# A change to a kernel

A Trainium2 kernel in raw Bass. Each change is traced through the code before it is run; then its result is given, and at the end why.

## The inputs

From the reference program:

~~~python
D_MODEL = 1024
BATCH = 1
SEQ = 512
DEPTH = 2
DEC_BATCH = 8
DEC_SEQ = 4
PAST_LEN = 256
PAGE_SIZE = 128
N_EVEN = (DEPTH + 1) // 2
N_ODD = DEPTH // 2
A_WIDTH = D_MODEL // 4
A_KERNEL = 3
DIL_GROUPS = ((128, 1), (512, 4), (2048, 16))
N_GROUPS_B = len(DIL_GROUPS)
HEADS_PER_GROUP = 4
HEAD_DIM = 64
B_QKV = N_GROUPS_B * HEADS_PER_GROUP * HEAD_DIM
B_OUT = HEADS_PER_GROUP * HEAD_DIM
IN_COLS = 3 * A_WIDTH + 3 * B_QKV
MIX_OUT = A_WIDTH + B_OUT
C_WIDTH = D_MODEL
C_KERNEL = 31
N_EXPERT_GROUPS = 4
EXPERTS_PER_GROUP = 8
N_EXPERTS = N_EXPERT_GROUPS * EXPERTS_PER_GROUP
TOP_K_IN_GROUP = 2
D_EXPERT = D_MODEL // 4
RMS_EPS = 1e-6
LN_EPS = 1e-5
NEG_INF = -1e30
kernel_name = "hybrid_shortconv_dilated_conformer_hmoe_step"
~~~

The reference program's inputs, by name, type and shape:

~~~text
x_prompt: float32 [1, 512, 1024]
x_sample: float32 [8, 4, 1024]
state_shortconv: float32 [1, 8, 2, 256]
cache_kv_w128: float32 [1, 8, 128, 2, 4, 64]
cache_kv_w512: float32 [1, 8, 256, 2, 4, 64]
cache_kv_w2048: float32 [1, 8, 256, 2, 4, 64]
state_conformer: float32 [1, 8, 30, 1024]
g_mix: float32 [2, 1024]
g_ffn: float32 [2, 1024]
g_final: float32 [1024]
w_in: float32 [1, 1024, 3072]
conv_a_w: float32 [1, 3, 256]
w_out: float32 [1, 512, 1024]
w_pw1: float32 [1, 1024, 2048]
b_pw1: float32 [1, 2048]
dw_w: float32 [1, 31, 1024]
dw_b: float32 [1, 1024]
ln_g: float32 [1, 1024]
ln_b: float32 [1, 1024]
w_pw2: float32 [1, 1024, 1024]
b_pw2: float32 [1, 1024]
w_router_group: float32 [2, 1024, 4]
b_router_group: float32 [2, 4]
w_router_expert: float32 [2, 1024, 32]
b_router_expert: float32 [2, 32]
w_gate: float32 [2, 32, 1024, 256]
w_up: float32 [2, 32, 1024, 256]
w_down: float32 [2, 32, 256, 1024]
~~~

## The kernel

This version passes the check below. Parts that the changes do not touch are left out, as marked.

~~~python
from contextlib import ExitStack
import concourse.bass as bass
import numpy as np
from concourse import mybir
F32 = mybir.dt.float32
BF16 = mybir.dt.bfloat16
I32 = mybir.dt.int32
ALU = mybir.AluOpType
ACT = mybir.ActivationFunctionType
AX = mybir.AxisListType
P = 128
D = 1024
KD = D // P
SEQ = 512
DEC_B, DEC_T = 8, 4
SAMPLES = DEC_B * DEC_T
TOK = SEQ + SAMPLES
TILES = 5
HALF = TOK // 2
ROWS = [P, P, P, P, SAMPLES]
GROUPS = 3
HD = 64
SCALE = HD ** -0.5
NEG = -1e30
EXPERTS = 32
EGROUPS = 4
JOB = 64
ASSIGNED = 2 * TOK
MORE = (ASSIGNED - 1) // JOB
SLOT = 6144
SLOTS = 4
MSLOTS = SLOTS + 2
PIECE = 1024
CK = 31
PE_CONV = (1, 4, 6, 7)
DVE_CONV = tuple(c for c in range(KD) if c not in PE_CONV)
PW1_SLOT = (2, 3, 0, 1)
LN_PART = ((256, TOK), (0, 256))
PW2_ORDER = (4, 2, 3, 0, 1)
PART_AT = (2, 5, 7)
DVE_TAPS = (((0, 1, 17),), ((0, 17, 31),), ((2, 1, 25),), ((2, 25, 31), (3, 1, 10)), ((3, 10, 25),),
            ((3, 25, 31), (5, 1, 19)), ((5, 19, 31),), ())
UP = SEQ + CK - 1
US = DEC_T + CK - 1
KEYS = [128, 256, 64]
KOFF = [0, 128, 384]
CACHED = 448
KV = 2 * CACHED + 4 * 256
C_ID, C_TRI, C_MEAN = 0, 128, 256
C_SM = 384
C_SMALL = C_SM + CACHED + 3 * SAMPLES
C_IOTAP, C_THR, C_VALID, C_SEL = C_SMALL, C_SMALL + 32, C_SMALL + 40, C_SMALL + 45
C_ROW, C_JOB, C_CODE, C_HALF = C_SEL + 36, C_SEL + 100, C_SEL + 148, C_SEL + 158
C_E64, C_MOD, C_END = C_JOB, C_HALF + 1, C_HALF + 5
JOBS = EXPERTS + MORE
SKIP = 4096
C_FOLD = C_SM + 512
V_GAIN = 0
V_GPK = 32
V_BP1, V_DWB, V_LNG, V_LNB, V_CA, V_DW = 48, 64, 72, 80, 88, 94
V_RB = V_DW + KD * CK
V_RW = V_RB + 72
V_END = V_RW + 2 * KD * 64
A_HT = 0
A_QK = A_HT + KD * TOK
A_V = A_QK + 12 * TOK
A_GB = A_V + TILES * 768
A_U = A_GB + 2 * TOK
A_YT = A_U + 2 * 514 + 2 * 48
A_AIN = A_YT + 2 * TOK
A_XN0 = A_QK
A_SC = 1408
A_PT = A_SC + 2 * 512
A_ST = A_PT + 2 * 512
A_NB = A_ST + 64
A_PTC = 0
A_PTN = A_PTC + 512
A_OS = A_PTN + 384
R_QBD = KV * 2
R_PS = R_QBD + 1536
BATCHES = [(kind, u, 2 * c + hh) for c in range(2) for kind in range(2) for u in range(2) for hh in range(2)]
B_U = KD * TOK
B_US = B_U + KD * UP
B_C = B_US + KD * DEC_B * US
B_SIG = B_C + KD * TOK
B_WIN = B_SIG + 2 * TOK
B_STD = B_WIN + SAMPLES * CK
B_ROW = B_STD + TOK
M_XN = 0
M_HT = TILES * D
M_W = 0
M_R = 2 * SLOT
M_ROW = M_R + 2560
M_JOB = M_ROW + 10 * JOB
M_G = 2 * SLOT
M_XT = M_G + 3 * D
M_SG = M_XT + D
M_ACT = M_SG + P
M_AT = M_ACT + 2 * P
M_Y = M_AT + P
M_EX = M_Y + 3 * 512
M_EXT = M_EX + D
M_GF = 2 * SLOT - D
ARENA = max(B_ROW + D, A_YT + 4 * TOK, M_EXT + 512)
def program(nc, x_in, w_mix0, kv_in, w_out, w_pw1, w_pw2, w_moe, smalls, consts, masks, rows, st_a, st_c,
            y_out, k_out, v_out, ua_p_out, ua_s_out, uc_p_out, uc_s_out):
    ctx = ExitStack()
    with ctx:
        def sb(name, shape, dt=F32):
            return ctx.enter_context(nc.sbuf_tensor(name, shape, dt))
        def sem(name):
            return ctx.enter_context(nc.semaphore(name))
        xn_dram = nc.dram_tensor("normed_rows", (TOK, D), F32, kind="Internal").ap()
        ys_dram = nc.dram_tensor("expert_outputs", (4 * TOK, 512), F32, kind="Internal").ap()
        spare_dram = nc.dram_tensor("spare_rows", (JOB, 32), F32, kind="Internal").ap()
        ring = sb("ring", [P, SLOTS, SLOT])
        X = sb("X", [P, TILES, D])
        cst = sb("cst", [P, C_END])
        sv = sb("sv", [P, V_END])
        ar = sb("ar", [P, ARENA])
        stat = sb("stat", [P, 3, 8])
        vec = sb("vec", [P, 64])
        mb = sb("mb", [P, P + 512], BF16)
        eps = sb("eps", [P, 2])
        cw = sb("cw", [P, TILES, 2])
        ix = sb("ix", [P, TILES, 2], I32)
        tb = sb("tb", [P, JOBS], I32)
        ixg = sb("ixg", [P, 3], I32)
        ixe = sb("ixe", [P, 1], I32)
        ixy = sb("ixy", [P, 4], I32)
        tg = mb[:, 0:4 * MORE + 2].bitcast(I32)
        jt = sb("jt", [1, 2 * EXPERTS], I32)
        psum = ctx.enter_context(nc.psum_tensor("psum", [P, 8, 512], F32))
        def view(off, n, pat=None, parts=P, **dims):
            a = ar[0:parts, off:off + n]
            return a.rearrange(pat, **dims) if pat else a
        ident = cst[:, C_ID:C_ID + P]
        mean_of = cst[:, C_MEAN:C_MEAN + P]
        def bcast(ap, shape):
            return ap.to_broadcast(shape)
        x_in_done = [sem(f"x_in_done_{i}") for i in range(TILES)]
# ... lines 142 to 159 left out
        turned = sem("turned")
# ... lines 161 to 228 left out
                self.jobs = sem("jobs")
# ... lines 230 to 233 left out
                self.seen = sem("seen")
                self.rows_in = [sem(f"rows_in_{v}") for v in range(3)]
                self.rows_turned = sem("rows_turned")
                self.rows_kept = sem("rows_kept")
# ... lines 238 to 264 left out
        moe, ex = Moe(), [Further(0), Further(1)]
# ... lines 266 to 292 left out
        sg = view(M_SG, P)
        av = [view(M_ACT + P * b, P) for b in range(2)]
        aT = view(M_AT, P)
        yj = [view(M_Y + 512 * b, 512) for b in range(3)]
        yg = [ring[:, i, 4096:4096 + 2 * D] for i in range(4)] + [view(M_G, 2 * D)]
        xe = view(M_EX, D, parts=JOB)
        xeT = view(M_EXT, 512, "p (k t) -> p k t", k=KD)
        ye = cst[:, C_SM:C_SM + 512]
        sge, ave, aTe = (view(M_EXT + P * b, P) for b in range(3))
        def slot(u):
            return ring[:, u, :] if u < SLOTS else view(M_W + SLOT * (u - SLOTS), SLOT)
        def pieces(u):
            return slot(u).rearrange("p (c x) -> p c x", x=PIECE)
        def loads_before(n, u):
            return n * len(range(u, EXPERTS, MSLOTS))
        def over_experts(eng, body):
            body(0, True, MSLOTS)
            with eng.Fori(1, EXPERTS // MSLOTS) as it:
                body(it, False, MSLOTS)
            body(EXPERTS // MSLOTS, False, EXPERTS % MSLOTS)
        def later(first, u):
            return not first or u > 0
        def hT_of(call):
            return view(M_HT if call % 2 else A_HT, KD * TOK, "p (k t) -> p k t", k=KD)
        def xn_of(call):
            o = (A_XN0, M_XN, A_XN0, M_XN, M_HT)[call]
            return view(o, TILES * D, "p (i c) -> p i c", i=TILES)
        def wait_residual(eng, call, s, i):
            if call == 0:
                eng.wait_ge(x_in_done[i], 16)
            else:
                eng.wait_ge(x_updated, TILES * (call - 1) + s + 1)
        def tiles_of(call):
            return list(enumerate(PW2_ORDER if call == 3 else (4, 0, 1, 2, 3) if call % 2 else range(TILES)))
        def turn_bank(call, s, h):
            return 6 + h if call % 2 else (2 * s + h) % 4
        def diags(n):
            o = 4096 + CK * 32 * (n % 2)
            return ring[:, n // 2, o:o + CK * 32].rearrange("p (j c) -> p j c", j=CK)
        parts = ring[:, 2, 4096:6144].rearrange("p (i t) -> p i t", i=4)
        fold = cst[:, C_FOLD:C_FOLD + 32]
        def wait_conv(eng, k):
            eng.wait_ge(sconv_kept, k + 1)
            if k in PE_CONV:
                eng.wait_ge(pe_conv_kept, PE_CONV.index(k) + 1)
            else:
                eng.wait_ge(conv_done, k + 1 - sum(c < k for c in PE_CONV))
        def kt_of(b):
            return ring[:, b // 3, KV * (b % 3):KV * (b % 3) + 2 * CACHED].rearrange("p (r t) -> p r t", r=2)
        def v_of(b):
            o = KV * (b % 3) + 2 * CACHED
            return ring[:, b // 3, o:o + 1024].rearrange("p (t c) -> p t c", t=4)
        VT = [(P, 0), (P, 1), (P, 1), (64, 2)]
        def spans(n):
            kind, u, _ = BATCHES[n]
            ends = (P, 3 * P) if kind == 0 and u == 0 else (2 * P, 4 * P)
            return [(2 * u, 0, ends[0]), (2 * u + 1, ends[0], ends[1])]
        @block.sync
        def _(sp):
            sp.dma_start(cst[:, :], consts).then_inc(consts_in, 16)
            sp.dma_start(sv[:, :], smalls).then_inc(smalls_in, 16)
            for i in range(3):
                sp.wait_ge(x_in_done[i], 16)
# ... lines 356 to 366 left out
            def experts(n):
# ... lines 368 to 381 left out
                for u in range(SLOTS, MSLOTS):
                    sp.dma_start(pieces(u), w_moe[n, u].rearrange("c p x -> p c x")).then_inc(moe.w_in[u], 16)
                def weights(it, jobs):
                    for u in range(jobs):
                        sp.wait_ge(moe.down_done, MSLOTS * it + (EXPERTS * n + u + 1 - MSLOTS))
                        sp.sem_inc(moe.seen, 1)
                        b = (u - 2) % MSLOTS
                        sp.wait_ge(moe.w_in[b], 16 * it + 16 * (loads_before(n, b) + (u >= 2)))
                        sp.dma_start(pieces(u), w_moe[n, bass.ds(MSLOTS * it + u, 1), :, :, :].rearrange(
                            "a c p x -> p (a c) x")).then_inc(moe.w_in[u], 16)
# ... lines 392 to 394 left out
            def fetch(n):
                sp.wait_ge(moe.all_out, n + 1)
                for i in range(TILES):
                    src = ys_dram.rearrange("(t q) c -> t (q c)", q=4)[P * i:P * i + ROWS[i], :]
                    sp.dma_start(yg[i][0:ROWS[i], :], src).then_inc(moe.fetched[i], 16)
# ... lines 400 to 421 left out
        def _(pool):
# ... lines 423 to 445 left out
            def experts(n):
                pool.dma_start(spare_dram, cst[0:JOB, C_FOLD:C_FOLD + 32]).then_inc(ex[n].out, 16)
                pool.wait_ge(moe.places, n + 1)
                nc.gpsimd.memset(xg[0], 0.0).then_inc(moe.rows_clear, 1)
                pool.wait_ge(moe.jobs, n + 1)
                nc.gpsimd.memset(xg[1], 0.0).then_inc(moe.rows_clear, 1)
                pool.wait_ge(moe.tokens, 4 * n + 4)
                nc.gpsimd.memset(xg[2], 0.0).then_inc(moe.rows_clear, 1)
                pool.wait_ge(moe.xn_out, 16 * TILES * (n + 1))
                def rows_of(pair, u, first=False):
                    v = (u // 2) % 3
                    if not first:
                        pool.wait_ge(moe.rows_turned, pair + (16 * n - 2))
                    else:
                        pool.wait_ge(moe.rows_clear, 3 * n + v + 1)
                    nc.gpsimd.tensor_copy(ixg[:, v:v + 1], tg[:, bass.ds(pair, 1)]).then_inc(moe.ix_ready, 1)
                    pool.wait_ge(moe.ix_ready, pair + (16 * n + 1))
                    pool.sem_inc(moe.seen, 1)
                    pool.indirect_dma_start(xg[v], None, xn_dram, bass.IndirectOffsetOnAxis(ixg[:, v:v + 1], 0),
                                            bounds_check=TOK - 1, oob_is_err=False).then_inc(moe.rows_in[v], 16)
                def chunk_rows(chunk):
                    pool.wait_ge(ex[n].turned, chunk + 1)
                    o = nc.s_assert_within(chunk + MORE, MORE, 2 * MORE,
                                           skip_runtime_bounds_check_because="at most MORE chunks and one empty")
                    nc.gpsimd.tensor_copy(ixe[0:JOB, 0:1], tg[0:JOB, bass.ds(o, 1)]).then_inc(ex[n].ix, 1)
                    pool.wait_ge(ex[n].ix, chunk + 1)
                    pool.sem_inc(moe.seen, 1)
                    pool.indirect_dma_start(xe, None, xn_dram, bass.IndirectOffsetOnAxis(ixe[0:JOB, 0:1], 0),
                                            bounds_check=TOK - 1, oob_is_err=False).then_inc(ex[n].rows, 16)
                def chunk_out(chunk):
                    pool.wait_ge(ex[n].kept, chunk + 2)
                    o = nc.s_assert_within(chunk + EXPERTS, EXPERTS, JOBS - 1,
                                           skip_runtime_bounds_check_because="at most MORE chunks")
                    nc.gpsimd.tensor_copy(ixy[:, 3:4], tb[:, bass.ds(o, 1)]).then_inc(ex[n].iy, 1)
                    pool.wait_ge(ex[n].iy, chunk + 1)
                    pool.sem_inc(moe.seen, 1)
                    pool.indirect_dma_start(ys_dram, bass.IndirectOffsetOnAxis(ixy[:, 3:4], 0), ye, None,
                                            bounds_check=4 * TOK - 1, oob_is_err=False).then_inc(ex[n].out, 16)
                def further(it, u):
                    def count(what):
                        return pool.value_load(jt[0:1, bass.ds(MSLOTS * it + (EXPERTS * what + u), 1)],
                                               min_val=0, max_val=MORE)
                    chunks = count(0)
                    with pool.If(chunks > 0):
                        before = count(1)
                        with pool.Fori(0, chunks) as c:
                            chunk_rows(before + c + 1)
                            chunk_out(before + c)
                def outputs(it, u):
                    b = u % 3
                    pool.wait_ge(moe.y_kept, MSLOTS * it + (EXPERTS * n + u + 1))
                    nc.gpsimd.tensor_copy(ixy[:, b:b + 1], tb[:, bass.ds(MSLOTS * it + u, 1)]).then_inc(moe.iy_ready, 1)
                    pool.wait_ge(moe.iy_ready, MSLOTS * it + (EXPERTS * n + u + 1))
                    pool.sem_inc(moe.seen, 1)
                    pool.indirect_dma_start(ys_dram, bass.IndirectOffsetOnAxis(ixy[:, b:b + 1], 0), yj[b], None,
                                            bounds_check=4 * TOK - 1, oob_is_err=False).then_inc(moe.y_out[b], 16)
                def body(it, gathers, jobs=MSLOTS):
                    for u in range(jobs):
                        if u % 2 == 0 and gathers:
                            rows_of(3 * it + (u // 2 + 4), u + 8)
                        further(it, u)
                        outputs(it, u)
                for v in range(3):
                    rows_of(v, 2 * v, True)
                nc.gpsimd.memset(xe, 0.0).then_inc(pool_link, 1)
                pool.wait_ge(pool_link, 3 + 2 * n)
                nc.gpsimd.tensor_copy(ixe[0:JOB, 0:1], tg[0:JOB, MORE:MORE + 1]).then_inc(ex[n].ix, 1)
                pool.wait_ge(ex[n].turned, 1)
                pool.wait_ge(ex[n].ix, 1)
                pool.indirect_dma_start(xe, None, xn_dram, bass.IndirectOffsetOnAxis(ixe[0:JOB, 0:1], 0),
                                        bounds_check=TOK - 1, oob_is_err=False).then_inc(ex[n].rows, 16)
                rows_of(3, 6)
                with pool.Fori(0, 4) as it:
                    body(it, True)
                body(4, False)
                body(5, False, EXPERTS % MSLOTS)
            experts(0)
            pool.wait_ge(hT_ready, 30)
            nc.gpsimd.memset(cu[:, :, 0:CK - 1], 0.0).then_inc(pool_link, 1)
            def make_diags(n):
                o = V_DW + CK * PE_CONV[n]
                nc.gpsimd.tensor_tensor(diags(n), bcast(fold[:, None, :], [P, CK, 32]),
                                        bcast(sv[:, o:o + CK][:, :, None], [P, CK, 32]), ALU.mult
                                        ).then_inc(diag_made, 1)
# ... lines 530 to 549 left out
        def _(act):
# ... lines 551 to 553 left out
            def link(ins):
                links[0] += 1
                ins.then_inc(act_link, 1)
                act.wait_ge(act_link, links[0])
# ... lines 558 to 644 left out
            def experts(n):
# ... lines 646 to 653 left out
                act.sem_inc(ex[n].kept, 1)
                act.wait_ge(moe.jobs, n + 1)
                def silu(it, u, first):
                    act.wait_ge(moe.gu_done, MSLOTS * it + (EXPERTS * n + u + 1))
                    if not first or u:
                        act.wait_ge(moe.act_ready, MSLOTS * it + (EXPERTS * n + u))
                    nc.scalar.activation(sg, psum[:, u % 2, 0:P], ACT.Silu).then_inc(moe.sg_ready, 1)
                def keep_y(it, u, first):
                    b = u % 3
                    act.wait_ge(moe.down_done, MSLOTS * it + (EXPERTS * n + u + 1))
                    if not first or u >= 3:
                        act.wait_ge(moe.y_out[b], 32 * it + 16 * (n * len(range(b, EXPERTS, 3)) + u // 3))
                    nc.scalar.activation(yj[b], psum[:, 4 + u % 2, :], ACT.Copy).then_inc(moe.y_kept, 1)
                def further(it, u):
                    def count(what):
                        return act.value_load(jt[0:1, bass.ds(MSLOTS * it + (EXPERTS * what + u), 1)],
                                                min_val=0, max_val=MORE)
                    chunks = count(0)
                    with act.If(chunks > 0):
                        before = count(1)
                        with act.Fori(0, chunks) as c:
                            act.wait_ge(ex[n].gu, before + c + 1)
                            nc.scalar.activation(sge, psum[:, 6, 0:P], ACT.Silu).then_inc(ex[n].sg, 1)
                            act.wait_ge(ex[n].out, 16 * (before + c) + 16)
                            act.sem_inc(moe.seen, 1)
                            act.wait_ge(ex[n].down, before + c + 1)
                            nc.scalar.activation(ye, psum[:, 6, :], ACT.Copy).then_inc(ex[n].kept, 1)
                def finish(it, u, first):
                    further(it, u)
                    keep_y(it, u, first)
                def body(it, first, jobs):
                    for u in range(jobs):
                        silu(it, u, first)
                        if later(first, u):
                            finish(it, u - 1, first)
                over_experts(act, body)
                finish(EXPERTS // MSLOTS, EXPERTS % MSLOTS - 1, False)
                if n == 1:
                    act.dma_start(gfin, rows[1:2, :].to_broadcast([P, D])).then_inc(row_in, 16)
                for b in range(3):
                    act.wait_ge(moe.y_out[b], 16 * (n + 1) * len(range(b, EXPERTS, 3)))
# ... lines 695 to 702 left out
            def keep_sconv(c):
                act.wait_ge(sconv_summed, c + 1)
                out = cT[:, c, SEQ:TOK]
                nc.scalar.activation(out, out, ACT.Identity, bias=sv[:, V_DWB + c:V_DWB + c + 1]
                                     ).then_inc(sconv_kept, 1)
            def keep_parts(n):
                act.wait_ge(part_done, n + 1)
                if n:
                    act.wait_ge(pe_conv_done, n)
                nc.scalar.activation(parts, psum[:, 4:8, :], ACT.Copy).then_inc(part_kept, 1)
            def keep_pe_conv(n):
                c = PE_CONV[n]
                act.wait_ge(pe_conv_done, n + 1)
                nc.scalar.activation(cT[:, c, 0:SEQ], psum[:, 4, :], ACT.Identity,
                                     bias=sv[:, V_DWB + c:V_DWB + c + 1]).then_inc(pe_conv_kept, 1)
            def first_tap(c):
                act.wait_ge(u_ready, c + 1)
                nc.scalar.activation(cT[:, c, 0:SEQ], cu[:, c, 0:SEQ], ACT.Identity,
                                     scale=sv[:, V_DW + CK * c:V_DW + CK * c + 1],
                                     bias=sv[:, V_DWB + c:V_DWB + c + 1]).then_inc(tap0_made, 1)
            for c in range(KD):
                act.wait_ge(z_done, 2 * c + 1)
                if c >= 2:
                    act.wait_ge(u_ready, c - 1)
                nc.scalar.activation(sigm[:, c % 2, :].rearrange("p (h t) -> p h t", h=2), psum[:, 0:2, 0:HALF],
                                     ACT.Sigmoid, bias=sv[:, V_BP1 + 8 + c:V_BP1 + 9 + c]).then_inc(sig_ready, 1)
                if c:
                    keep_sconv(c - 1)
# ... lines 731 to 736 left out
            act.wait_ge(u_ready, KD)
            act.dma_start(brow, rows[0:1, :].to_broadcast([P, D])).then_inc(row_in, 16)
            keep_sconv(7)
            keep_parts(3)
# ... lines 741 to 746 left out
            for h, (lo, hi) in enumerate(LN_PART):
# ... lines 748 to 750 left out
                for k in range(KD):
                    act.wait_ge(scaled, KD * h + k + 1)
                    nc.scalar.activation(cT[:, k, lo:hi], cT[:, k, lo:hi], ACT.Silu,
                                         scale=sv[:, V_LNG + k:V_LNG + k + 1],
                                         bias=sv[:, V_LNB + k:V_LNB + k + 1]).then_inc(swish_done, 1)
            act.wait_ge(outs_done, 16 * 8)
            norm(3)
# ... lines 758 to 760 left out
        def _(dve):
            links = [0]
            def link(ins):
                links[0] += 1
                ins.then_inc(dve_link, 1)
                dve.wait_ge(dve_link, links[0])
# ... lines 767 to 773 left out
            def norm(call, update):
# ... lines 775 to 779 left out
                for s in range(TILES + 1):
# ... lines 781 to 789 left out
                    if s:
                        t = order[s - 1]
                        r = ROWS[t]
                        for h in range(2):
                            dve.wait_ge(turned, 10 * call + 2 * (s - 1) + h + 1)
                            g = sv[:, V_GAIN + 8 * call + 4 * h:V_GAIN + 8 * call + 4 * h + 4]
                            nc.vector.tensor_tensor(
# ... lines 797 to 828 left out
            def short_tap(c, j):
                yp = yT[:, c, 0:SEQ]
                ys = yT[:, c, SEQ:TOK].rearrange("p (b t) -> p b t", b=DEC_B)
                w = sv[:, V_CA + 3 * c + j:V_CA + 3 * c + j + 1]
                for dst, src in ((yp, uP[:, c, j:j + SEQ]), (ys, uS[:, c, :, j:j + 4])):
                    if j == 0:
                        link(nc.vector.tensor_scalar(dst, src, w, None, ALU.mult))
                    else:
                        link(nc.vector.scalar_tensor_tensor(out=dst, in0=src, scalar=w, in1=dst,
                                                            op0=ALU.mult, op1=ALU.add))
            def short_gate(c):
                nc.vector.tensor_tensor(yT[:, c, :], yT[:, c, :], gB[:, c, :], ALU.mult).then_inc(ya_made, 1)
            def keep_samples():
                dve.wait_ge(so_turned, 1)
                for r in range(2):
                    for hh in range(2):
                        for bb in range(2):
                            c = P * (2 * bb + r)
                            src = psum[64 * hh:64 * hh + 64, 7, c:c + P].rearrange("p (q c) -> p q c", q=4)
                            o = 16 * bb + 4 * (2 * r + hh)
                            dst = yT[64 * hh:64 * hh + 64, 2 + r, SEQ:TOK].rearrange(
                                "p (q b t) -> p q b t", q=4, b=2)[:, :, bb, :]
                            nc.vector.tensor_copy(dst, src[:, :, o:o + 4]).then_inc(so_kept, 1)
            def maxima(n):
                kind, u, h = BATCHES[n]
                dve.wait_ge(s_done, n + 1)
                if (kind, u) == (0, 0):
                    link(nc.vector.tensor_reduce(stt[:, 0, 0, 0, h:h + 1], psum[:, n % 2, 0:P], AX.X, ALU.max,
                                                 negate=True))
                    nc.vector.tensor_reduce(stt[:, 0, 0, 1, h:h + 1], psum[:, n % 2, P:3 * P], AX.X, ALU.max,
                                            negate=True).then_inc(max_ready, 1)
                else:
                    nc.vector.tensor_reduce(stt[:, 0, kind, 2 * u:2 * u + 2, h],
                                            psum[:, n % 2, :].rearrange("p (t k) -> p t k", t=2),
                                            AX.X, ALU.max, negate=True).then_inc(max_ready, 1)
            def keep_turned(n):
                dve.wait_ge(pt_done, n + 1)
                if n >= 2:
                    dve.wait_ge(o_done, n - 1)
                w = spans(n)[1][2]
                nc.vector.tensor_copy(pT[n % 2][:, 0:w], psum[:, 2 + n % 2, 0:w]).then_inc(pt_kept, 1)
# ... lines 870 to 935 left out
            def combine(n):
                def update(i):
                    r = ROWS[i]
                    dve.wait_ge(moe.fetched[i], 16 * (n + 1))
                    for k in range(2):
                        if k:
                            dve.wait_ge(moe.combined, TILES * n + i + 1)
                        nc.vector.scalar_tensor_tensor(out=X[0:r, i, :], in0=yg[i][0:r, D * k:D * k + D],
                                                       scalar=cw[0:r, i, k:k + 1], in1=X[0:r, i, :],
                                                       op0=ALU.mult, op1=ALU.add
                                                       ).then_inc(x_updated if k else moe.combined, 1)
                return update
            def experts(n):
                o = [M_R]
                def new(k, pat=None, **dims):
                    o[0] += k
                    return view(o[0] - k, k, pat, **dims)
                def const(c, k):
                    return cst[:, c:c + k]
                S5 = [P, TILES, EXPERTS]
                new(TOK)
                L = new(180, "p (i e) -> p i e", i=TILES)
# ... lines 958 to 976 left out
                def tt_(out, a, b, op):
                    link(nc.vector.tensor_tensor(out, a, b, op))
                def ts_(out, a, s1, s2, op0, op1=ALU.bypass):
                    link(nc.vector.tensor_scalar(out, a, s1, s2, op0, op1))
                def red(out, a, op):
                    link(nc.vector.tensor_reduce(out, a, AX.X, op))
                def first_of(onehot, values, top, scratch, idx, iota, iotap, shape):
                    tt_(scratch, values, bcast(top[:, :, None], shape), ALU.is_ge)
                    link(nc.vector.scalar_tensor_tensor(
                        out=scratch, in0=scratch, scalar=-100.0, in1=bcast(iotap[:, None, :], shape),
                        op0=ALU.mult, op1=ALU.add))
                    red(idx, scratch, ALU.min)
                    tt_(onehot, bcast(iota[:, None, :], shape), bcast(idx[:, :, None], shape), ALU.is_equal)
# ... lines 990 to 1030 left out
                cnt = base[:, TILES, :]
                def before(out, counts, incl):
                    link(nc.vector.tensor_tensor_scan(incl, counts, one, 0.0, ALU.add, ALU.bypass))
                    tt_(out, incl, counts, ALU.subtract)
# ... lines 1035 to 1049 left out
                R = view(M_ROW, 10 * JOB, "p (i r) -> p i r", i=10)
                C = view(M_JOB, 480, "p (i j) -> p i j", i=10)
# ... lines 1052 to 1062 left out
                link(nc.vector.tensor_copy(jt[0:1, 0:EXPERTS], extra[0:1, :]))
                nc.vector.tensor_copy(jt[0:1, EXPERTS:2 * EXPERTS], xb[0:1, :]).then_inc(moe.jobs, 1)
                dve.wait_ge(moe.table, n + 1)
                link(nc.vector.tensor_scalar(tb[:, :], psum[:, 7, 0:JOBS], 2.0, const(C_HALF, 1), ALU.mult, ALU.add))
                for e in range(2):
                    mine = slice(64 * e, 64 * e + 64)
                    nc.vector.tensor_scalar(tg[mine, 0:MORE], tb[mine, e:EXPERTS:2], 2, None,
                                            ALU.arith_shift_right).then_inc(moe.tokens, 1)
                nc.vector.tensor_scalar(tg[0:JOB, MORE:2 * MORE], tb[0:JOB, EXPERTS:JOBS], 2, None,
                                        ALU.arith_shift_right).then_inc(moe.tokens, 1)
                nc.vector.tensor_scalar(tg[0:JOB, 2 * MORE:2 * MORE + 1], psum[0:JOB, 7, 0:1], 0.0, float(SKIP),
                                        ALU.mult, ALU.add).then_inc(moe.tokens, 1)
                def keep_rows(pair, first=False):
                    dve.wait_ge(moe.rows_turned, pair + (16 * n + 1))
                    if not first:
                        dve.wait_ge(moe.gu_done, 2 * pair + EXPERTS * n)
                    for h in range(2):
                        g = sv[:, V_GPK + 8 * n + 4 * h:V_GPK + 8 * n + 4 * h + 4]
                        nc.vector.tensor_tensor(
                            xt[:, 4 * h:4 * h + 4, :],
                            psum[:, 3 + 4 * h, :].rearrange("p (k t) -> p k t", k=4),
                            bcast(g[:, :, None], [P, 4, P]), ALU.mult).then_inc(moe.rows_kept, 1)
                keep_rows(0, True)
                def gate_up(it, u, first):
                    dve.wait_ge(moe.sg_ready, MSLOTS * it + (EXPERTS * n + u + 1))
                    if not first or u >= 2:
                        dve.wait_ge(moe.at_done, MSLOTS * it + (EXPERTS * n + u - 1))
                    nc.vector.tensor_tensor(av[u % 2], sg, psum[:, u % 2, P:2 * P], ALU.mult
                                            ).then_inc(moe.act_ready, 1)
                def keep_at(it, u, first):
                    dve.wait_ge(moe.at_done, MSLOTS * it + (EXPERTS * n + u + 1))
                    if not first or u:
                        dve.wait_ge(moe.down_done, MSLOTS * it + (EXPERTS * n + u))
                    nc.vector.tensor_copy(aT, psum[:, 2, 0:P]).then_inc(moe.at_kept, 1)
                def further(it, u):
                    def count(what):
                        return dve.value_load(jt[0:1, bass.ds(MSLOTS * it + (EXPERTS * what + u), 1)],
                                                min_val=0, max_val=MORE)
                    chunks = count(0)
                    with dve.If(chunks > 0):
                        before = count(1)
                        with dve.Fori(0, chunks) as c:
                            dve.wait_ge(ex[n].turned, before + c + 2)
                            nc.vector.tensor_tensor(
                                xeT, psum[:, 7, :].rearrange("p (k t) -> p k t", k=KD),
                                bcast(sv[:, V_GPK + 8 * n:V_GPK + 8 * n + 8][:, :, None], [P, KD, JOB]), ALU.mult
                                ).then_inc(ex[n].turns_kept, 1)
                            dve.wait_ge(ex[n].sg, before + c + 1)
                            nc.vector.tensor_tensor(ave, sge, psum[:, 6, P:2 * P], ALU.mult).then_inc(ex[n].act, 1)
                            dve.wait_ge(ex[n].at, before + c + 1)
                            nc.vector.tensor_copy(aTe, psum[:, 7, 0:P]).then_inc(ex[n].atk, 1)
                def body(it, first, jobs):
                    for u in range(jobs):
                        if later(first, u):
                            keep_at(it, u - 1, first)
                        gate_up(it, u, first)
                        if u % 2 and jobs == MSLOTS:
                            keep_rows(3 * it + (u // 2 + 1))
                        if later(first, u):
                            further(it, u - 1)
                over_experts(dve, body)
                keep_at(EXPERTS // MSLOTS, EXPERTS % MSLOTS - 1, False)
                further(EXPERTS // MSLOTS, EXPERTS % MSLOTS - 1)
            dve.wait_ge(outs_done, 16 * 6)
            norm(1, add_from_psum(1, wo_done))
# ... lines 1128 to 1160 left out
            def sample_sums(c):
                dve.wait_ge(sconv_made, c + 1)
                nc.vector.tensor_reduce(cT[:, c, SEQ:TOK].rearrange("p (b t) -> p b t", b=DEC_B), win[c % 2],
                                        AX.X, ALU.add).then_inc(sconv_summed, 1)
# ... lines 1165 to 1205 left out
        def _(pe):
            mm, tr = nc.tensor.matmul, nc.tensor.transpose
            pe.wait_ge(consts_in, 16)
            def turn(call, s):
                i = tiles_of(call)[s][1]
                r = ROWS[i]
                pe.wait_ge(xn_ready, TILES * call + s + 1)
                for h in range(2):
                    back = 1 if call % 2 else 2
                    if s >= back:
                        pe.wait_ge(hT_ready, 10 * call + 2 * (s - back) + h + 1)
                    for k in range(4):
                        t = tr(psum[:, turn_bank(call, s, h), P * k:P * k + r],
                               xn_of(call)[0:r, i, P * (4 * h + k):P * (4 * h + k) + P], ident[0:r, 0:r])
                    t.then_inc(turned, 1)
            def stay_warm(times, bank=0):
                for _ in range(times):
                    mm(psum[:, bank, 0:C_SM], ident, cst[:, 0:C_SM], start=True, stop=True)
# ... lines 1224 to 1281 left out
            def sample_turns():
                pe.wait_ge(ss_norm, 1)
                for t_, (rows_, _) in enumerate(VT):
                    tr(psum[0:rows_, 6, P * t_:P * t_ + P], ps[:, P * t_:P * t_ + rows_], ident)
                for g in range(GROUPS):
                    t = tr(psum[0:32, 7, P * g:P * g + P], ps[:, CACHED + 32 * g:CACHED + 32 * g + 32], ident)
                t.then_inc(ss_turned, 1)
            def sample_outs(bb):
                pe.wait_ge(ss_kept, 3)
                for s_, (rows_, g) in enumerate([(SAMPLES, g) for g in range(GROUPS)] + VT):
                    for q in range(4):
                        new = s_ < GROUPS
                        w = view((A_PTN if new else A_PTC) + P * (s_ if new else s_ - GROUPS) + 32 * q, 32, parts=rows_)
                        v = vS[0:SAMPLES, 4, 256 * g:256 * g + 256] if new else v_of(2 * q + bb)[0:rows_, s_ - GROUPS, :]
                        t = mm(psum[32 * q:32 * q + 32, 6, 256 * bb:256 * bb + 256], w, v, start=s_ == 0,
                               stop=s_ == GROUPS + 3, tile_position=(0, 32 * q))
                if bb:
                    t.then_inc(so_done, 1)
            def sample_outs_turned():
                pe.wait_ge(so_sum, 1)
                for c in range(4):
                    t = tr(psum[:, 7, P * c:P * c + P], view(A_OS + P * c, P), ident)
                t.then_inc(so_turned, 1)
# ... lines 1305 to 1324 left out
            def turned_scores(n):
                pe.wait_ge(exp_done, 2 * n + 2)
                if n < 2:
                    pe.wait_ge(proj_kept, 21)
                else:
                    pe.wait_ge(pt_kept, n - 1)
                for b in range(spans(n)[1][2] // P):
                    t = tr(psum[:, 2 + n % 2, P * b:P * b + P], sc[n % 2][:, P * b:P * b + P], ident)
                t.then_inc(pt_done, 1)
# ... lines 1334 to 1409 left out
            def experts(n):
# ... lines 1411 to 1426 left out
                mm(psum[:, 5, 0:160], mean_of, mk, start=True, stop=True)
                mm(psum[:, 6, 0:160], cst[:, C_TRI:C_TRI + P], mk, start=True, stop=True).then_inc(moe.ranks, 1)
                stay_warm(12)
                pe.wait_ge(moe.places, n + 1)
                R = view(M_ROW, 10 * JOB, "p (i r) -> p i r", i=10)
                C = view(M_JOB, 480, "p (i j) -> p i j", i=10)
# ... lines 1433 to 1438 left out
                stay_warm(7)
                pe.wait_ge(moe.jobs, n + 1)
                def turn_rows(it, v, first=False):
                    pe.wait_ge(moe.rows_in[v % 3], 16 * it + 16 * (n * len(range(v % 3, 16, 3)) + v // 3 + 1))
                    if not first:
                        pe.wait_ge(moe.rows_kept, MSLOTS * it + (2 * v + 32 * n))
                    rows_ = xg[v % 3].rearrange("t (d k) -> t k d", k=KD)
                    for k in range(KD):
                        o = P * (k % 4)
                        t = tr(psum[:, 3 + 4 * (k // 4), o:o + P], rows_[:, k, :], ident)
                    t.then_inc(moe.rows_turned, 1)
                def gate_up(it, u, first):
                    pe.wait_ge(moe.w_in[u], 16 * it + (16 * loads_before(n, u) + 16))
                    if not first or u >= 2:
                        pe.wait_ge(moe.act_ready, MSLOTS * it + (EXPERTS * n + u - 1))
                    w = slot(u)[:, 0:4096].rearrange("p (k f c) -> p k f c", k=KD, f=2)
                    for k in range(KD):
                        if k % 4 == 0:
                            pe.wait_ge(moe.rows_kept, MSLOTS * it + (EXPERTS * n + 2 * (u // 2) + 1 + k // 4))
                        if k == 5 and later(first, u):
                            turn_act(it, u - 1, first)
                        for f in range(2):
                            t = mm(psum[64 * f:64 * f + 64, u % 2, 0:2 * P],
                                   xt[:, k, 64 * (u % 2):64 * (u % 2) + 64], w[:, k, f, :],
                                   start=k == 0, stop=k == KD - 1)
                    t.then_inc(moe.gu_done, 1)
                def further(it, u, last):
                    def count(what):
                        return pe.value_load(jt[0:1, bass.ds(MSLOTS * it + (EXPERTS * what + u), 1)],
                                                min_val=0, max_val=MORE)
                    chunks = count(0)
                    w = slot(u % MSLOTS)[:, 0:4096].rearrange("p (k f c) -> p k f c", k=KD, f=2)
                    with pe.If(chunks > 0):
                        before = count(1)
                        with pe.Fori(0, chunks) as c:
                            pe.wait_ge(moe.rows_kept, MSLOTS * it + (EXPERTS * n + 2 * min(u // 2 + 2, last)))
                            pe.wait_ge(ex[n].rows, 16 * (before + c) + 16)
                            pe.sem_inc(moe.seen, 1)
                            rows_ = xe.rearrange("t (d k) -> t k d", k=KD)
                            for k in range(KD):
                                t = tr(psum[:, 7, JOB * k:JOB * k + JOB], rows_[:, k, :], ident[0:JOB, 0:JOB])
                            t.then_inc(ex[n].turned, 1)
                            pe.wait_ge(ex[n].kept, before + c + 1)
                            pe.wait_ge(ex[n].turns_kept, before + c + 1)
                            for k in range(KD):
                                for f in range(2):
                                    t = mm(psum[64 * f:64 * f + 64, 6, 0:2 * P], xeT[:, k, :], w[:, k, f, :],
                                           start=k == 0, stop=k == KD - 1)
                            t.then_inc(ex[n].gu, 1)
                            pe.wait_ge(ex[n].act, before + c + 1)
                            tr(psum[:, 7, 0:P], ave, ident).then_inc(ex[n].at, 1)
                            pe.wait_ge(ex[n].atk, before + c + 1)
                            for k in range(2):
                                for h in range(2):
                                    o = 4096 + D * k + 512 * h
                                    t = mm(psum[64 * h:64 * h + 64, 6, :], aTe[:, 64 * k:64 * k + 64],
                                           slot(u % MSLOTS)[:, o:o + 512], start=k == 0, stop=k == 1)
                            t.then_inc(ex[n].down, 1)
                def turn_act(it, u, first):
                    pe.wait_ge(moe.act_ready, MSLOTS * it + (EXPERTS * n + u + 1))
                    if not first or u:
                        pe.wait_ge(moe.at_kept, MSLOTS * it + (EXPERTS * n + u))
                    tr(psum[:, 2, 0:P], av[u % 2], ident).then_inc(moe.at_done, 1)
                def down(it, u, first):
                    pe.wait_ge(moe.at_kept, MSLOTS * it + (EXPERTS * n + u + 1))
                    if not first or u >= 2:
                        pe.wait_ge(moe.y_kept, MSLOTS * it + (EXPERTS * n + u - 1))
                    for k in range(2):
                        for h in range(2):
                            o = 4096 + D * k + 512 * h
                            t = mm(psum[64 * h:64 * h + 64, 4 + u % 2, :], aT[:, 64 * k:64 * k + 64],
                                   slot(u % MSLOTS)[:, o:o + 512], start=k == 0, stop=k == 1)
                    t.then_inc(moe.down_done, 1)
                def body(it, first, jobs):
                    for u in range(jobs):
                        gate_up(it, u, first)
                        if u % 2 and jobs == MSLOTS:
                            turn_rows(it, u // 2 + 1)
                        if later(first, u):
                            further(it, u - 1, 4 if jobs == MSLOTS else 1)
                            down(it, u - 1, first)
                pe.sem_inc(ex[n].turned, 1)
                turn_rows(0, 0, True)
                over_experts(pe, body)
                last = EXPERTS // MSLOTS, EXPERTS % MSLOTS - 1
# ... lines 1524 to 1545 left out
            def fold_parts(n):
                pe.wait_ge(fold_made, 1)
                pe.wait_ge(part_kept, n + 1)
                for i in range(4):
                    t = mm(psum[32 * i:32 * i + 32, 4, :], fold, parts[:, i, :], start=True, stop=True,
                           tile_position=(0, 32 * i))
                t.then_inc(pe_conv_done, 1)
            def mean(k):
                wait_conv(pe, k)
                for h, (lo, hi) in enumerate(LN_PART):
                    t = mm(psum[:, h, 0:hi - lo], mean_of, cT[:, k, lo:hi], start=k == 0, stop=k == KD - 1)
                return t
# ... lines 1558 to 1587 left out
            def variance(h):
                lo, hi = LN_PART[h]
                for k in range(KD):
                    pe.wait_ge(squared_late if h else squared, k + 1)
                    t = mm(psum[:, 6 + h, 0:hi - lo], mean_of, hT2[:, k, lo:hi], start=k == 0, stop=k == KD - 1)
                t.then_inc(var_done, 1)
# ... lines 1594 to 1632 left out
def prompt_masks():
    p = np.arange(P)
    q, k = p[:, None], p[None, :]
    ok = [k >= q, k <= q]
    ok += [k <= q, (k <= q) & (q % 4 == k % 4)]
    return np.concatenate([np.where(o, 0, NEG) for o in ok], 1).astype(np.float32)
def blocks_of(w):
    k, n = w.shape[0] // P, w.shape[1]
    return w.reshape(k, P, n).transpose(1, 0, 2).reshape(P, k * n)
def kernel(**inputs):
# ... lines 1643 to 1670 left out
    moe = np.empty((2, EXPERTS, P, SLOT), np.float32)
# ... lines 1672 to 1677 left out
    def col(v):
        return v.reshape(-1, P).T
    def spread(v):
        return np.broadcast_to(v.reshape(1, -1), (P, v.size))
# ... lines 1682 to 1700 left out
    args = [nc.dram_tensor(n, v.shape, F32, kind="ExternalInput").ap() for n, v in arrays.items()]
    args += [nc.dram_tensor("out_" + n, s, F32, kind="ExternalOutput").ap() for n, s in outs.items()]
# ... lines 1703 to 1715 left out
~~~

## The check

Each version is built for the chip and then run in the instruction-level simulator with its race detector on. The run must end, and the outputs must be finite and agree with the reference within bounds. A version can fail by a data race, a semaphore race, a deadlock, NaN or inf, wrong values, a read of memory that it has not written, or a refusal by the build. The simulator fills memory that was never written with NaN and refuses most reads of bytes that still belong to an earlier tile.

## Change 1, to the kernel above

~~~diff
--- before.py
+++ after.py
@@ -128,7 +128,7 @@
         ixg = sb("ixg", [P, 3], I32)
         ixe = sb("ixe", [P, 1], I32)
         ixy = sb("ixy", [P, 4], I32)
-        tg = mb[:, 0:4 * MORE + 2].bitcast(I32)
+        tg = mb[:, 0:4 * MORE + 4].bitcast(I32)
         jt = sb("jt", [1, 2 * EXPERTS], I32)
         psum = ctx.enter_context(nc.psum_tensor("psum", [P, 8, 512], F32))
         def view(off, n, pat=None, parts=P, **dims):
@@ -298,7 +298,7 @@
         xe = view(M_EX, D, parts=JOB)
         xeT = view(M_EXT, 512, "p (k t) -> p k t", k=KD)
         ye = cst[:, C_SM:C_SM + 512]
-        sge, ave, aTe = (view(M_EXT + P * b, P) for b in range(3))
+        sge, ave, aTe = ([sv[:, V_RW + 512 * n + P * b:V_RW + 512 * n + P * b + P] for n in range(2)] for b in range(3))
         def slot(u):
             return ring[:, u, :] if u < SLOTS else view(M_W + SLOT * (u - SLOTS), SLOT)
         def pieces(u):
@@ -465,8 +465,8 @@
                                             bounds_check=TOK - 1, oob_is_err=False).then_inc(moe.rows_in[v], 16)
                 def chunk_rows(chunk):
                     pool.wait_ge(ex[n].turned, chunk + 1)
-                    o = nc.s_assert_within(chunk + MORE, MORE, 2 * MORE,
-                                           skip_runtime_bounds_check_because="at most MORE chunks and one empty")
+                    o = nc.s_assert_within(chunk + MORE, MORE, 2 * MORE + 1,
+                                           skip_runtime_bounds_check_because="at most MORE chunks and two empty")
                     nc.gpsimd.tensor_copy(ixe[0:JOB, 0:1], tg[0:JOB, bass.ds(o, 1)]).then_inc(ex[n].ix, 1)
                     pool.wait_ge(ex[n].ix, chunk + 1)
                     pool.sem_inc(moe.seen, 1)
@@ -489,7 +489,7 @@
                     with pool.If(chunks > 0):
                         before = count(1)
                         with pool.Fori(0, chunks) as c:
-                            chunk_rows(before + c + 1)
+                            chunk_rows(before + c + 2)
                             chunk_out(before + c)
                 def outputs(it, u):
                     b = u % 3
@@ -499,10 +499,12 @@
                     pool.sem_inc(moe.seen, 1)
                     pool.indirect_dma_start(ys_dram, bass.IndirectOffsetOnAxis(ixy[:, b:b + 1], 0), yj[b], None,
                                             bounds_check=4 * TOK - 1, oob_is_err=False).then_inc(moe.y_out[b], 16)
-                def body(it, gathers, jobs=MSLOTS):
+                def body(it, gathers, jobs=MSLOTS, first=False):
                     for u in range(jobs):
                         if u % 2 == 0 and gathers:
                             rows_of(3 * it + (u // 2 + 4), u + 8)
+                        if first and u == 0:
+                            chunk_rows(1)
                         further(it, u)
                         outputs(it, u)
                 for v in range(3):
@@ -515,7 +517,8 @@
                 pool.indirect_dma_start(xe, None, xn_dram, bass.IndirectOffsetOnAxis(ixe[0:JOB, 0:1], 0),
                                         bounds_check=TOK - 1, oob_is_err=False).then_inc(ex[n].rows, 16)
                 rows_of(3, 6)
-                with pool.Fori(0, 4) as it:
+                body(0, True, first=True)
+                with pool.Fori(1, 4) as it:
                     body(it, True)
                 body(4, False)
                 body(5, False, EXPERTS % MSLOTS)
@@ -673,7 +676,7 @@
                         before = count(1)
                         with act.Fori(0, chunks) as c:
                             act.wait_ge(ex[n].gu, before + c + 1)
-                            nc.scalar.activation(sge, psum[:, 6, 0:P], ACT.Silu).then_inc(ex[n].sg, 1)
+                            nc.scalar.activation(sge[n], psum[:, 6, 0:P], ACT.Silu).then_inc(ex[n].sg, 1)
                             act.wait_ge(ex[n].out, 16 * (before + c) + 16)
                             act.sem_inc(moe.seen, 1)
                             act.wait_ge(ex[n].down, before + c + 1)
@@ -1070,7 +1073,7 @@
                                             ALU.arith_shift_right).then_inc(moe.tokens, 1)
                 nc.vector.tensor_scalar(tg[0:JOB, MORE:2 * MORE], tb[0:JOB, EXPERTS:JOBS], 2, None,
                                         ALU.arith_shift_right).then_inc(moe.tokens, 1)
-                nc.vector.tensor_scalar(tg[0:JOB, 2 * MORE:2 * MORE + 1], psum[0:JOB, 7, 0:1], 0.0, float(SKIP),
+                nc.vector.tensor_scalar(tg[0:JOB, 2 * MORE:2 * MORE + 2], psum[0:JOB, 7, 0:2], 0.0, float(SKIP),
                                         ALU.mult, ALU.add).then_inc(moe.tokens, 1)
                 def keep_rows(pair, first=False):
                     dve.wait_ge(moe.rows_turned, pair + (16 * n + 1))
@@ -1102,15 +1105,17 @@
                     with dve.If(chunks > 0):
                         before = count(1)
                         with dve.Fori(0, chunks) as c:
-                            dve.wait_ge(ex[n].turned, before + c + 2)
-                            nc.vector.tensor_tensor(
-                                xeT, psum[:, 7, :].rearrange("p (k t) -> p k t", k=KD),
-                                bcast(sv[:, V_GPK + 8 * n:V_GPK + 8 * n + 8][:, :, None], [P, KD, JOB]), ALU.mult
-                                ).then_inc(ex[n].turns_kept, 1)
                             dve.wait_ge(ex[n].sg, before + c + 1)
-                            nc.vector.tensor_tensor(ave, sge, psum[:, 6, P:2 * P], ALU.mult).then_inc(ex[n].act, 1)
+                            nc.vector.tensor_tensor(ave[n], sge[n], psum[:, 6, P:2 * P], ALU.mult).then_inc(ex[n].act, 1)
                             dve.wait_ge(ex[n].at, before + c + 1)
-                            nc.vector.tensor_copy(aTe, psum[:, 7, 0:P]).then_inc(ex[n].atk, 1)
+                            nc.vector.tensor_copy(aTe[n], psum[:, 7, 0:P]).then_inc(ex[n].atk, 1)
+                            keep_chunk(before + c + 1)
+                def keep_chunk(chunk):
+                    dve.wait_ge(ex[n].turned, chunk + 2)
+                    nc.vector.tensor_tensor(
+                        xeT, psum[:, 7, :].rearrange("p (k t) -> p k t", k=KD),
+                        bcast(sv[:, V_GPK + 8 * n:V_GPK + 8 * n + 8][:, :, None], [P, KD, JOB]), ALU.mult
+                        ).then_inc(ex[n].turns_kept, 1)
                 def body(it, first, jobs):
                     for u in range(jobs):
                         if later(first, u):
@@ -1118,6 +1123,8 @@
                         gate_up(it, u, first)
                         if u % 2 and jobs == MSLOTS:
                             keep_rows(3 * it + (u // 2 + 1))
+                        if first and u == 1:
+                            keep_chunk(0)
                         if later(first, u):
                             further(it, u - 1)
                 over_experts(dve, body)
@@ -1472,28 +1479,30 @@
                         before = count(1)
                         with pe.Fori(0, chunks) as c:
                             pe.wait_ge(moe.rows_kept, MSLOTS * it + (EXPERTS * n + 2 * min(u // 2 + 2, last)))
-                            pe.wait_ge(ex[n].rows, 16 * (before + c) + 16)
-                            pe.sem_inc(moe.seen, 1)
-                            rows_ = xe.rearrange("t (d k) -> t k d", k=KD)
-                            for k in range(KD):
-                                t = tr(psum[:, 7, JOB * k:JOB * k + JOB], rows_[:, k, :], ident[0:JOB, 0:JOB])
-                            t.then_inc(ex[n].turned, 1)
                             pe.wait_ge(ex[n].kept, before + c + 1)
-                            pe.wait_ge(ex[n].turns_kept, before + c + 1)
                             for k in range(KD):
                                 for f in range(2):
                                     t = mm(psum[64 * f:64 * f + 64, 6, 0:2 * P], xeT[:, k, :], w[:, k, f, :],
                                            start=k == 0, stop=k == KD - 1)
                             t.then_inc(ex[n].gu, 1)
                             pe.wait_ge(ex[n].act, before + c + 1)
-                            tr(psum[:, 7, 0:P], ave, ident).then_inc(ex[n].at, 1)
+                            tr(psum[:, 7, 0:P], ave[n], ident).then_inc(ex[n].at, 1)
                             pe.wait_ge(ex[n].atk, before + c + 1)
+                            turn_chunk(before + c + 1)
                             for k in range(2):
                                 for h in range(2):
                                     o = 4096 + D * k + 512 * h
-                                    t = mm(psum[64 * h:64 * h + 64, 6, :], aTe[:, 64 * k:64 * k + 64],
+                                    t = mm(psum[64 * h:64 * h + 64, 6, :], aTe[n][:, 64 * k:64 * k + 64],
                                            slot(u % MSLOTS)[:, o:o + 512], start=k == 0, stop=k == 1)
                             t.then_inc(ex[n].down, 1)
+                            pe.wait_ge(ex[n].turns_kept, before + c + 2)
+                def turn_chunk(chunk):
+                    pe.wait_ge(ex[n].rows, 16 * chunk + 16)
+                    pe.sem_inc(moe.seen, 1)
+                    rows_ = xe.rearrange("t (d k) -> t k d", k=KD)
+                    for k in range(KD):
+                        t = tr(psum[:, 7, JOB * k:JOB * k + JOB], rows_[:, k, :], ident[0:JOB, 0:JOB])
+                    t.then_inc(ex[n].turned, 1)
                 def turn_act(it, u, first):
                     pe.wait_ge(moe.act_ready, MSLOTS * it + (EXPERTS * n + u + 1))
                     if not first or u:
@@ -1514,6 +1523,10 @@
                         gate_up(it, u, first)
                         if u % 2 and jobs == MSLOTS:
                             turn_rows(it, u // 2 + 1)
+                        if first and u == 1:
+                            pe.wait_ge(moe.rows_kept, EXPERTS * n + 4)
+                            turn_chunk(0)
+                            pe.wait_ge(ex[n].turns_kept, 1)
                         if later(first, u):
                             further(it, u - 1, 4 if jobs == MSLOTS else 1)
                             down(it, u - 1, first)
~~~

### Trace

1. Hunks in order.
 - `tg` grows from 66 to 68 bf16 columns of `mb`.
 - `sge, ave, aTe` move from `M_EXT` to `sv` at `V_RW + 512 * n`.
 - `chunk_rows` gets limit `2 * MORE + 1`, and Pool's loop fetches `before + c + 2`.
 - Pool's `body` gains `first`, with `chunk_rows(1)`; trip 0 leaves the Fori.
 - ACT writes `sge[n]`.
 - The SKIP fill covers two columns, reading `psum[0:JOB, 7, 0:2]`.
 - DVE moves the `xeT` copy into `keep_chunk` at the chunk's end, with `keep_chunk(0)` at trip 0, u = 1.
 - PE moves the transposes into `turn_chunk` after `atk`, waits `turns_kept` at the chunk's end, and adds `turn_chunk(0)` at u = 1.

2. Index sizes. MORE = 1087 // 64 = 16. `tg` has 34 int32 columns: 0..15 pairs, 16..31 chunks, 32 and 33 SKIP. With all 16 chunks the last request is 15 + 2 = 17, so o = 33, inside both the assertion and `tg`. Column 33 is written by the widened `tensor_scalar`, shape [64, 2] on both sides, still one `tokens` increment, so `4 * n + 4` still means all four. Its source, bank 7 columns 0:2, is part of the table `psum[:, 7, 0:JOBS]` that DVE has just read after `moe.table`. The value 4096 exceeds TOK - 1 = 1087, so such rows are skipped. `mb` has 640 columns, so 68 fit; its other users are in lines left out.

3. Do `sge`, `ave` and `aTe` destroy live data? Each n covers `V_RW + 512 * n` to +384, inside the 2 * 8 * 64 = 1024 columns. This is router-weight space by its name; the router's matmuls, and the split of the columns between n = 0 and n = 1, are in lines left out. With 512 columns per n, as the size suggests, each layer writes only its own router weights, and only after its router results produced `jt`. The reads follow writes by name: ACT `sge[n]`, DVE `ave[n]` after `sg`, PE after `act`, DVE `aTe[n]` after `at`, PE after `atk`. The operands are plain fp32 [128, 128] SBUF slices, with only one PSUM input in the DVE multiply.

4. First trip by hand, n = 0. PE increments `turned` to 1. Pool gathers chunk 0 into the cleared `xe`: `ix` = 1, `rows` reaches 16. PE at u = 1 runs `gate_up(1)`, then `turn_rows(0, 1)` into banks 3 and 7. It next waits `rows_kept` >= 4. DVE gives 2 in `keep_rows(0)` and 2 in `keep_rows(1)`, which precedes `keep_chunk(0)`. PE then writes bank 7, `turned` = 2; DVE waits 0 + 2 and copies; `turns_kept` = 1; PE's wait closes. The next `turn_rows`, at u = 3, therefore finds bank 7 free.

5. Can that point deadlock? DVE reaches `keep_rows(1)` after `keep_at(0)`, which needs `at_done` 1 from `turn_act` at k = 5 of PE's `gate_up(1)`, before the new wait. DVE's `gate_up(1)` needs ACT's second silu, which needs `gu_done` 2 and `act_ready` 1, both earlier. Pool issued chunk 0 before `rows_of(3, 6)`, whose wait of 1 on `rows_turned` is met by `turn_rows(0, 0)`. Pool's `rows_of(4, 8)` waits 2, met by `turn_rows(0, 1)`; then `chunk_rows(1)` waits `turned` 2, met by `turn_chunk(0)`. No cycle.

6. Loop counts for chunk m = before + c. On entry: `turned` = m + 2, `turns_kept` = m + 1, `kept` = m + 1 once the previous output is copied. PE transposes m + 1 after waiting `rows` 16 * (m + 1) + 16; Pool fetched it as the previous chunk's `+ 2`, or as `chunk_rows(1)` when m = 0. That raises `turned` to m + 3, which is exactly Pool's wait for m + 2 and DVE's wait in `keep_chunk(m + 1)`. `turns_kept` becomes m + 2, which PE awaits. `ix` stands at m + 2 before Pool's copy and reaches m + 3, the value waited. For m = 15 the last gather is 17, still in range. Between experts the counts carry through `before`.

7. Are `xe` and `ixe` overwritten too early? Every later gather starts after `turned` has counted the preceding chunk's transposes, and those followed the preceding gather's full 16. Only one gather is in flight per semaphore, so the increments of two DMAs cannot mix, the hazard the Trainium skill's DMA page warns of.

8. Is `xeT` overwritten while PE reads it? `keep_chunk(m + 1)` follows `sg`, which follows `gu`, attached to the last gate/up matmul; the skill's TensorE page has matmuls complete in program order. The small tiles no longer overlay `xeT`, so its prefetched contents survive until the next use. In the other direction, the next gate/up relies on the closing `turns_kept` wait, or on the one of value 1 for chunk 0.

9. PSUM banks. Bank 7: PE writes the transposed `ave`, DVE copies `aTe`, PE waits `atk`, `turn_chunk` writes, DVE copies, PE waits `turns_kept`. Row transposes share the bank; the retained `rows_kept` wait at the loop's head covers them. At u = 5, for `further(4)`, it asks for 2 * min(4, 4) = 8, and pairs 0 to 3 are kept by then. `further(it, -1)` asks 6 * it + 2, the same point. Bank 6: down matmuls start after ACT (`sg`) and DVE (`act`) have read it; ACT's final copy waits `down`, while DVE is on bank 7. Next gate/up waits `kept`. No pair of engines is left unordered on one bank.

10. WAR on the small tiles: ACT rewrites `sge[n]` only after the next `gu`, and has already passed `down` of the previous chunk, which follows DVE's read through `act` and `atk`. DVE rewrites `ave[n]` after that `gu`, hence after PE's transpose, and `aTe[n]` after a later `at`, hence after the down matmuls.

11. Empty experts and the tail. With no chunks, `turn_chunk(0)` reads zeroed `xe`, ordered by `pool_link` and `rows`. The trailing transposed chunk is finite and never multiplied. One last gather remains unwaited: now of column T + 1 rather than column T, both empty. `win[1]`, at 17840 to 18832, overlaps `xe` at 18432; such a gather has only indices above TOK - 1 and lands nothing, but its order before the write of `win[1]` rests on waits, some of them in lines left out.

12. Does unrolling shift anything? `body(0)` plus `Fori(1, 4)` covers trips 0 to 3; gathers go to pairs 4..15 as before. Python integers reach `bass.ds` and the waits as in `over_experts`. `s_assert_within` with the plain integer 17 is unknown builder behaviour and carries no finding.

13. Weighing: no fault follows from the printed lines. The riskiest new access is the early transpose into bank 7, closed by `pe.wait_ge(moe.rows_kept, EXPERTS * n + 4)` before it and `turns_kept` after it. The residual doubt is the unseen router-weight layout in `sv`. The forecast is a pass.

Verdict before the run: it passes the check (chance of passing: 79 in 100).

### Result

The version passed the check. It also gave the right result on a Trainium2 chip.

## Why change 1 passed

A near version failed with a data race:

~~~text
RaceCondition: Single-core race (core 0)
WRITE(ar) without proper synchronization with prior op READ(ar) which is PE instruction #3183, but this WRITE is only synchronized with PE instructions through #3181.
Prior Instruction I-12995 :  PE Matmult out=[dt.float32@psum_set+265216:[[4096, 64], [1, 512]]] in=[dt.float32@ar_set+10752:[[19968, 128], [1, 512]], dt.float32@ar_set+19712:[[19968, 128], [1, 64]]] start_tensor_calc=True stop_tensor_calc=False tile_size=(128, 64) tile_position=(0, 64) 
[cut]
~~~

From that version to this one (the hunks that bear on the fault; 2 others are left out):

~~~diff
--- before.py
+++ after.py
@@ -299,5 +299,5 @@
         xeT = view(M_EXT, 512, "p (k t) -> p k t", k=KD)
         ye = cst[:, C_SM:C_SM + 512]
-        sge, ave, aTe = (view(M_EXT + P * b, P) for b in range(3))
+        sge, ave, aTe = ([sv[:, V_RW + 512 * n + P * b:V_RW + 512 * n + P * b + P] for n in range(2)] for b in range(3))
         def slot(u):
             return ring[:, u, :] if u < SLOTS else view(M_W + SLOT * (u - SLOTS), SLOT)
@@ -1107,7 +1107,7 @@
                         with dve.Fori(0, chunks) as c:
                             dve.wait_ge(ex[n].sg, before + c + 1)
-                            nc.vector.tensor_tensor(ave, sge, psum[:, 6, P:2 * P], ALU.mult).then_inc(ex[n].act, 1)
+                            nc.vector.tensor_tensor(ave[n], sge[n], psum[:, 6, P:2 * P], ALU.mult).then_inc(ex[n].act, 1)
                             dve.wait_ge(ex[n].at, before + c + 1)
-                            nc.vector.tensor_copy(aTe, psum[:, 7, 0:P]).then_inc(ex[n].atk, 1)
+                            nc.vector.tensor_copy(aTe[n], psum[:, 7, 0:P]).then_inc(ex[n].atk, 1)
                             keep_chunk(before + c + 1)
                 def keep_chunk(chunk):
@@ -1493,5 +1493,5 @@
                                 for h in range(2):
                                     o = 4096 + D * k + 512 * h
-                                    t = mm(psum[64 * h:64 * h + 64, 6, :], aTe[:, 64 * k:64 * k + 64],
+                                    t = mm(psum[64 * h:64 * h + 64, 6, :], aTe[n][:, 64 * k:64 * k + 64],
                                            slot(u % MSLOTS)[:, o:o + 512], start=k == 0, stop=k == 1)
                             t.then_inc(ex[n].down, 1)
~~~

The easiest place to break is the down projection. PE now issues `turn_chunk(before + c + 1)` before the matmuls that read `aTe[n]`, and `keep_chunk` waits only on `ex[n].turned`. DVE may therefore write `xeT` while those matmuls still read `aTe[n]`. The hunk moving `sge, ave, aTe` to `sv[:, V_RW + 512 * n + ...]` keeps this right, because the two no longer share bytes.

In the near version `aTe` was `view(M_EXT + P * b, P)` with b = 2. M_EXT is 19456, so `aTe` is ar columns 19712 to 19839, inside `xeT` (19456 to 19967). The message's prior read is a PE matmul with its 64-wide operand at `ar_set+19712` and its 512-wide operand at 10752, which is slot 5 at 6144 + 4096 + 512: the down matmul for k = 0, h = 1. The unnamed write is likely the `xeT` copy in `keep_chunk`, ordered only with the transposes.

The rule is in the message: a write needs synchronization with the prior read. In the kernel before the change `xeT` also lay over `aTe`, but its copy waited for transposes that PE issued after the preceding chunk's down matmuls.

The trace in hindsight. The forecast was right. Steps 6 and 8 to 10 decided most of it: the counts in step 6 recount correctly, and step 10 orders the small tiles against each other. Step 8 noted that "The small tiles no longer overlay `xeT`", but drew from it only that prefetched contents survive. It never asked whether the `xeT` write could meet the down matmuls' read of `aTe`, which is the near version's race.

Step 2 is false: "exceeds TOK - 1 = 1087"; TOK is 544, so TOK - 1 is 543, and 1087 is ASSIGNED - 1. The skip still holds.

Step 3 rested on the unseen router-weight layout and step 12 on `s_assert_within` with a plain integer; the result settles both for this run.

To carry over. When a prefetch moves a buffer's refill ahead of a later consumer on another engine, list every tile that overlays that buffer and check that the refill's wait covers the last read of each.
